# A change to a kernel

A Trainium2 kernel in Tile. Each change is traced through the code before it is run; then its result is given, and at the end why.

## The inputs

From the reference program:

~~~python
D_MODEL = 2048
BATCH = 1
SEQ = 256
DEPTH = 1
DEC_BATCH = 8
DEC_SEQ = 8
PAST_LEN = 2048
PAGE_SIZE = 128
MIX_WIDTH = D_MODEL
LRU_WIDTH = MIX_WIDTH // 2
LRU_BLOCKS = 8
LRU_BLOCK = LRU_WIDTH // LRU_BLOCKS
CONV_WIDTH = 4
LRU_C = 8.0
RWKV_WIDTH = MIX_WIDTH - LRU_WIDTH
RWKV_HEAD = 64
RWKV_HEADS = RWKV_WIDTH // RWKV_HEAD
DECAY_LORA = 64
A_LORA = 64
G_LORA = 160
SHIFT_WIDTH = 3 * RWKV_WIDTH + DECAY_LORA + A_LORA + G_LORA
P_TOTAL = 2 * LRU_WIDTH + SHIFT_WIDTH
RWKV_SPLITS = [RWKV_WIDTH, 2 * RWKV_WIDTH, 3 * RWKV_WIDTH,
               3 * RWKV_WIDTH + DECAY_LORA, 3 * RWKV_WIDTH + DECAY_LORA + A_LORA]
DECAY_SCALE = math.exp(-0.5)
N_MEM = 256
X_HEADS = 4
X_HEAD_DIM = D_MODEL // X_HEADS
D_FF = 4 * D_MODEL
LN_EPS = 1e-5
GN_EPS = 64e-5
ALPHA = (2 * DEPTH) ** 0.25
BETA = (8 * DEPTH) ** -0.25
kernel_name = "hymba_rglru_rwkv7_memxattn_step"
~~~

The reference program's inputs, by name, type and shape:

~~~text
x_prompt: float32 [1, 256, 2048]
x_sample: float32 [8, 8, 2048]
mem_prompt: float32 [1, 256, 2048]
cache_mem_k: float32 [1, 8, 256, 4, 512]
cache_mem_v: float32 [1, 8, 256, 4, 512]
state_lru_h: float32 [1, 8, 1024]
state_lru_conv: float32 [1, 8, 3, 1024]
state_rwkv_S: float32 [1, 8, 16, 64, 64]
state_rwkv_shift: float32 [1, 8, 3360]
w_in: float32 [1, 2048, 5408]
lru_conv_w: float32 [1, 4, 1024]
lru_conv_b: float32 [1, 1024]
lru_wa: float32 [1, 8, 128, 128]
lru_ba: float32 [1, 1024]
lru_wx: float32 [1, 8, 128, 128]
lru_bx: float32 [1, 1024]
lru_L: float32 [1, 1024]
rwkv_mu: float32 [1, 3360]
rwkv_w0: float32 [1, 1024]
rwkv_w_up: float32 [1, 64, 1024]
rwkv_a0: float32 [1, 1024]
rwkv_a_up: float32 [1, 64, 1024]
rwkv_g_up: float32 [1, 160, 1024]
rwkv_k_k: float32 [1, 1024]
rwkv_k_a: float32 [1, 1024]
rwkv_r_k: float32 [1, 16, 64]
rwkv_ln_w: float32 [1, 1024]
rwkv_ln_b: float32 [1, 1024]
w_out: float32 [1, 2048, 2048]
ln1_g: float32 [1, 2048]
ln1_b: float32 [1, 2048]
xa_wq: float32 [1, 2048, 2048]
xa_wk: float32 [1, 2048, 2048]
xa_wv: float32 [1, 2048, 2048]
xa_wo: float32 [1, 2048, 2048]
ln2_g: float32 [1, 2048]
ln2_b: float32 [1, 2048]
mlp_w1: float32 [1, 2048, 8192]
mlp_w2: float32 [1, 8192, 2048]
ln3_g: float32 [1, 2048]
ln3_b: float32 [1, 2048]
~~~

## The kernel

This version passes the check below. Parts that the changes do not touch are left out, as marked.

~~~python
import math
from contextlib import ExitStack
import numpy as np
import concourse.bass as bass
import concourse.tile as tile
from concourse import mybir
F32 = mybir.dt.float32
F32R = mybir.dt.float32r
AF = mybir.ActivationFunctionType
ALU = mybir.AluOpType
AX = mybir.AxisListType
PSUM = bass.MemoryType.PSUM
DRAM = bass.MemoryType.DRAM
D = 2048
NTOK = 320
NP = 256
KT = 16
HD = 64
NPAIR = 8
ALPHA = 2.0 ** 0.25
DECAY = math.exp(-0.5)
LN_EPS = 1e-5
GN_EPS = 64e-5
XSCALE = 512 ** -0.5
LRU_C = 8.0
T_CODE = [24, 25, 26]
WIN_TILES = []
# ... lines 28 to 30 left out
def _groups(n, first):
    g, m = [], 0
    while m < n:
        s = first if m == 0 else 1
        g.append((m, s))
        m += s
    return g
G_IN = _groups(len(WIN_TILES), 4)
G_SQ = _groups(16, 4)
G_V = [(0, 4), (4, 4), (8, 4), (12, 4)]
G_1 = _groups(16, 1)
G_WO = [(0, 4), (4, 2)] + [(m, 1) for m in range(6, 16)]
C_ID, C_BO, C_ONE, C_ML, C_MU = 0, 128, 256, 384, 384 + 320
C_BM = C_MU + 256
C_MB = C_BM + 8
C_N = C_MB + 64
def _const_block():
# ... lines 48 to 54 left out
    same = (t[:, None] // 8 == t[None, :] // 8).astype(np.float32)
# ... lines 56 to 58 left out
    c[:, C_ML:C_ML + 320] = np.tile(ml.reshape(64, 320), (2, 1))
    c[:, C_MU:C_MU + 256] = np.tile(mu.reshape(64, 256), (2, 1))
    c[:, C_BM:C_BM + 8] = (p[:, None] % 64 // 8 == np.arange(8)[None, :])
    off = (t[:, None] // 32 == t[None, :] // 32) & (t[:, None] // 16 > t[None, :] // 16)
    c[:, C_MB:C_MB + 64] = np.tile(off, (2, 1))
    return c
VEC = {}
# ... lines 66 to 72 left out
NVEC = _n
DER = {}
# ... lines 75 to 79 left out
NDER = _n
NTMP = 18
NPB = 3
MARGIN = 0.3
QUEUE = 0.7
NKV = 8
TB = 80
class Sched:
    def __init__(self):
        self.clock = 0.0
        self.free = {"V": 0.0, "A": 0.0, "G": 0.0}
        self.tasks = []
        self.cur = None
        self.poll = lambda: None
# ... lines 94 to 120 left out
    def pick(self, n, costs):
        t = self.clock if self.cur is None else max(self.clock, self.cur.t)
        return min(costs, key=lambda e: max(self.free[e], t) + costs[e][0] + costs[e][1] * n)
    def dma(self, t=2.5):
        if self.cur is not None:
            self.cur.t = max(self.clock, self.cur.t) + t
    def add(self, gen, name=None, after=0.0, eng=None):
        self.tasks.append(Task(gen, name, self.clock + after, eng is None, eng))
    def run(self, gen, name=None):
        task = Task(gen, name, self.clock)
        self.tasks.append(task)
        self.step(task)
    def alive(self, name):
        return any(t.name == name for t in self.tasks)
    def step(self, task):
        prev, self.cur = self.cur, task
        task.t = max(task.t, self.clock)
        try:
            x = next(task.gen)
            task.pe = x == PE
            task.eng = x if x in self.free else None
            if isinstance(x, float):
                task.t = max(task.t, self.clock) + x
        except StopIteration:
            self.tasks.remove(task)
        self.cur = prev
# ... lines 147 to 164 left out
    def drain(self, upto=None, until=None):
        while self.tasks and (upto is None or self.alive(upto)) and not (until and until()):
            t = min(self.tasks, key=lambda t: t.t)
            if t.pe:
                self.clock = max(self.clock, t.t)
            self.step(t)
class Task:
    def __init__(self, gen, name, t, pe=True, eng=None):
        self.gen, self.name, self.t, self.pe, self.eng = gen, name, t, pe, eng
PE = "PE"
class Eng:
    def __init__(self, eng, e, sch):
        self._x = (eng, e, sch)
    def __getattr__(self, op):
        eng, e, sch = self._x
        f = getattr(eng, op)
        def call(*a, **k):
            r = f(*a, **k)
            sch.account(e, op, a, k)
            return r
        return call
class Stream:
    def __init__(self, nc, sch, A, tt, raw, hp, lp, srcs, ahead_load, ahead_conv):
        self.nc, self.sch, self.A, self.tt = nc, sch, A, tt
        self.raw, self.hp, self.lp = raw, hp, lp
        self.srcs = srcs
        self.al, self.ac = ahead_load, ahead_conv
        self.n_load = self.n_conv = 0
        self.r, self.c = {}, {}
        self.pend = []
        sch.poll = self.poll
    def poll(self, upto=None):
        while self.pend:
            k, t, h, l, when = self.pend[0]
            if when > self.sch.clock and (upto is None or k > upto):
                return
            self.pend.pop(0)
            cur, self.sch.cur = self.sch.cur, None
            self.tt(l, t, h.bitcast(F32), ALU.subtract)
            self.sch.cur = cur
    def load(self):
        k = self.n_load
        t = self.raw.tile([128, 1024], F32, name="wraw")
        self.nc.sync.dma_start(t, self.srcs[k])
        self.r[k] = t
        self.n_load += 1
    def conv(self):
        k = self.n_conv
        t = self.r.pop(k)
        h = self.hp.tile([128, 1024], F32R, name="wh")
        l = self.lp.tile([128, 1024], F32R, name="wl")
        cur, self.sch.cur = self.sch.cur, None
        self.A.copy(h, t)
        self.sch.cur = cur
        self.pend.append((k, t, h, l, self.sch.free["A"]))
        self.c[k] = (h, l)
        self.n_conv += 1
    def get(self, i):
        while self.n_load < min(len(self.srcs), i + 1 + self.al):
            self.load()
        while self.n_conv < min(self.n_load, i + 1 + min(i, self.ac)):
            self.conv()
        self.poll(i)
        return self.c.pop(i)
def body(ctx, tc, I, O):
    nc = tc.nc
    ctx.enter_context(tc.manual_schedule())
    sch = Sched()
    V, A, G, T = (Eng(e, n, sch) for e, n in ((nc.vector, "V"), (nc.scalar, "A"), (nc.gpsimd, "G"), (nc.tensor, "T")))
    mult, add, sub, mx = ALU.mult, ALU.add, ALU.subtract, ALU.max
    def cols(ap):
        n = 1
        for d in ap.shape[1:]:
            n *= d
        return n
    def copy(out, in_):
        if sch.pick(cols(out), {"V": (0.12, 1.06e-3), "A": (0.22, 0.75e-3)}) == "V":
            V.tensor_copy(out, in_)
        else:
            A.copy(out, in_)
    def tt(out, a, b, op):
        e = sch.pick(cols(out), {"V": (0.12, 1.06e-3), "G": (0.15, 2.1e-3)})
        (V if e == "V" else G).tensor_tensor(out, a, b, op=op)
    cst = ctx.enter_context(tc.tile_pool(name="cst", bufs=1))
    up = ctx.enter_context(tc.tile_pool(name="units", bufs=1))
    rawp = ctx.enter_context(tc.tile_pool(name="wraw", bufs=4))
    hp = ctx.enter_context(tc.tile_pool(name="wh", bufs=3))
    lp = ctx.enter_context(tc.tile_pool(name="wl", bufs=3))
    psp = ctx.enter_context(tc.tile_pool(name="ps", bufs=8, space=PSUM))
    drp = ctx.enter_context(tc.tile_pool(name="dr", bufs=1, space=DRAM))
    def ax():
        return psp.tile([128, 512], F32, name="ps")
    K = cst.tile([128, C_N], F32, name="K")
    W = cst.tile([128, NVEC], F32, name="W")
    E = cst.tile([128, NDER], F32, name="E")
    ident = K[:, C_ID:C_ID + 128]
    bones = K[:, C_BO:C_BO + 128]
    ones = K[:, C_ONE:C_ONE + 128]
    ML = K[:, C_ML:C_ML + 320].rearrange("p (c s) -> p c s", c=5)
    MU = K[:, C_MU:C_MU + 256].rearrange("p (c a t) -> p c a t", c=2, a=2)
    BM = K[:, C_BM:C_BM + 8]
    MB = K[:, C_MB:C_MB + 64]
    def vec(name, i, w=1):
        return W[:, VEC[name] + i:VEC[name] + i + w]
    def der(name, i=0, w=1):
        return E[:, DER[name] + i:DER[name] + i + w]
    sh_out = cst.tile([128, 27, 9], F32, name="sh_out")
    cv_out = cst.tile([128, 8, 9, 3], F32, name="cv_out")
    h_out = cst.tile([128, 8, 9], F32, name="h_out")
    srcs = []
    base = {}
    def reg(key, name, i0, n):
        base[key] = len(srcs)
        srcs.extend(I[name][i0 + i] for i in range(n))
# ... lines 279 to 290 left out
    def mm_piece(i, p, g, act, N, ps, after=None):
# ... lines 292 to 306 left out
    def mm_group(first, g, act, N, after=None):
        ps = [ax() for _ in range(g)]
        for p in range(2 * g):
            mm_piece(first + p, p, g, act, N, ps, after)
        return ps
    def linear(name, groups, act, N, epilogue, last=None):
        pos = base[name]
        for m0, g in groups:
            ps = mm_group(pos, g, act, N, last if (m0, g) == groups[-1] else None)
            pos += 2 * g
            for i in range(g):
                epilogue(m0 + i, ps[i])
    def unit(i, n=NTOK, dt=F32R):
        return up.tile([128, 4, n], dt, tag=f"u{i}", name=f"u{i}")
    class Act:
        def __init__(self, units, n=NTOK, prod=None):
            self.H = [None] * 4
            self.L = [None] * 4
            self.units, self.n, self.prod = units, n, prod
            self.made = 0
            self.ahead = 2
        def need(self, kt):
            if self.prod is not None:
                while self.made <= min(kt, KT - 1):
                    self.prod(self.made)
                    self.made += 1
        def _get(self, kt):
            q = kt // 4
            if self.H[q] is None:
                self.H[q] = self.units[2 * q](self.n)
                self.L[q] = self.units[2 * q + 1](self.n)
            return q, kt % 4
        def h(self, kt):
            q, r = self._get(kt)
            return self.H[q][:, r, :]
        def l(self, kt):
            q, r = self._get(kt)
            return self.L[q][:, r, :]
        def __call__(self, kt):
            return self.h(kt), self.l(kt)
        def put(self, kt, raw):
            h, l = self(kt)
            A.copy(h, raw)
            tt(l, raw, h.bitcast(F32), sub)
    U = [lambda n, i=i: unit(i, n) for i in range(12)]
    Yraw = [unit(8 + i, dt=F32) for i in range(4)]
    def yt(m):
        return Yraw[m // 4][:, m % 4, :]
# ... lines 355 to 371 left out
        V.tensor_scalar(t1, t0, 2.0, None, op0=add)
# ... lines 373 to 383 left out
        V.scalar_tensor_tensor(t3, t2, 2.0, t3, op0=mult, op1=add)
        V.tensor_scalar(der("sp8", 0, 8), t3, LRU_C, None, op0=mult)
        V.tensor_scalar(der("nsp8", 0, 8), t3, -LRU_C, None, op0=mult)
    mk = drp.tile([16, 128, NP], F32, name="mk")
    mv = drp.tile([128, 2, D], F32, name="mv")
    with ExitStack() as mx_ctx:
        tp = mx_ctx.enter_context(tc.tile_pool(name="tmp", bufs=NTMP))
        pp = mx_ctx.enter_context(tc.tile_pool(name="pair", bufs=NPB))
        p2 = mx_ctx.enter_context(tc.tile_pool(name="pair2", bufs=2))
        p1 = mx_ctx.enter_context(tc.tile_pool(name="one", bufs=1))
        def tmp(n=NTOK):
            return tp.tile([128, 352], F32, name="t")[:, :n]
        xr = {}
        def x_tile(kt):
            xr[kt] = t = tmp()
            nc.sync.dma_start(t, I["x"][kt // 2][:, kt % 2, :])
            if kt % 2 and st.n_load < 4:
                st.load()
            if kt == 7:
                nc.sync.dma_start(W, I["vecs"])
                nc.sync.dma_start(K, I["cst"])
        def x_prod(kt):
            while len(xr) < min(kt + 4, KT):
                x_tile(len(xr))
            X.put(kt, xr[kt])
            if kt == 12:
                sch.add(derive(), "der", 1.0)
        X = Act(U[0:8], prod=x_prod)
        x_tile(0)
        st.load()
        code = p1.tile([128, NTOK], F32, name="code")
        sg = p1.tile([128, 2, NTOK], F32, name="sg")
        d1 = p1.tile([128, NTOK], F32, name="d1")
        nc.gpsimd.memset(d1, 0.0)
        MS = 64 * 16 + 16
        bm = [drp.tile([45 * MS], F32, name=f"bm{i}") for i in range(2)]
        bx = [drp.tile([45 * MS], F32, name=f"bx{i}") for i in range(2)]
# ... lines 421 to 423 left out
        def blocks(t, h):
            return bass.AP(tensor=t.tensor, offset=t.offset + 4 * h * MS, ap=[[64, 64], [8 * MS, 5], [1, 64]])
        def diag(t):
            return bass.AP(tensor=t.tensor, offset=t.offset, ap=[[MS, 40], [64, 16], [1, 16]])
        def shifted(j, ps, out):
            ue = tmp(329)
# ... lines 430 to 434 left out
            dd = tmp(329)
            tt(dd[:, 0:328], ue[:, 0:328], ue[:, 1:329], sub)
            G.tensor_copy(sh_out[:, j, 0:1], ue[:, 256:257])
            G.tensor_copy(sh_out[:, j, 1:9], us[:, :, 8:9].rearrange("p b o -> p (b o)"))
# ... lines 439 to 443 left out
        def codes(i, ps):
            z = tmp()
            yield from shifted(24 + i, ps, z)
            yield
            if i == 0:
                A.activation(code[0:64], z[0:64], AF.Tanh)
                A.copy(code[64:128], z[64:128])
            else:
                o = sg[:, i - 1, :]
                A.activation(o, z, AF.Tanh, scale=0.5)
                yield
                V.tensor_scalar(o, o, 0.5, 0.5, op0=mult, op1=add)
        def starts(ap):
            return [ap[:, 0:NP].rearrange("p (c t) -> p c t", t=64)[:, :, 0],
                    ap[:, NP:NTOK].rearrange("p (b t) -> p b t", t=8)[:, :, 0]]
        def c5(ap):
            return ap.rearrange("p (c t) -> p c t", t=64)
        HS = (slice(0, 64), slice(64, 128))
        LW = {}
        def loras(p):
            LW[p] = p2.tile([128, 128], F32, name="lw")
            nc.sync.dma_start(LW[p], I["lora"][p, :, 0])
        def mm(o, a, b, start=True, stop=True):
            T.matmul(o, a, b, start=start, stop=stop, skip_group_check=True)
        def rwkv(p, zr, zk, zv):
            while sch.alive("codes"):
                yield 0.5
            lw = LW.pop(p)
            k2 = tmp()
            A.activation(k2, zk, AF.Square, scale=vec("kk", p))
            pw, pa = ax(), ax()
            T.matmul(pw[:, :NTOK], lw[0:64, :], code[0:64, :], start=True, stop=True)
# ... lines 476 to 480 left out
            A.activation(wi, th, AF.Exp, scale=0.5 * DECAY, bias=der("pdec"))
            ta, km = th, tmp()
            A.activation(ta, pa[:, :NTOK], AF.Tanh, scale=0.5, bias=der("a0h", p))
            A.activation(km, ta, AF.Identity, scale=der("ka2", p), bias=der("ka1", p))
            for a, b in zip(starts(d1), starts(w)):
                G.tensor_copy(a, b)
                G.memset(b, 0.0)
# ... lines 488 to 491 left out
            G.tensor_scalar(ta, ta, 0.5, 0.5, op0=mult, op1=add)
            V.tensor_mul(km, zk, km)
            rk = tmp()
            V.scalar_tensor_tensor(rk, zr, vec("rk", p), km, op0=mult, op1=mult)
            kk = k2
            V.tensor_scalar(kk, pn[:, :NTOK], 1e-24, None, op0=mx)
            yield PE
            pb = ax()
            T.matmul(pb[:, :NTOK], bones, rk, start=True, stop=True)
            A.activation(kk, kk, AF.Sqrt)
            yield
            bv = pp.tile([128, NTOK], F32, name="bv")
            V.tensor_mul(bv, zv, pb[:, :NTOK])
            P, Pi = rk, w
            V.tensor_tensor_scan(P, w, d1, 0.0, op0=mult, op1=add)
            V.reciprocal(kk, kk)
            V.scalar_tensor_tensor(kk, zk, vec("kk", p), kk, op0=mult, op1=mult)
            yield
            tt(wi, wi, kk, mult)
            tt(kk, kk, ta, mult)
            AR = pp.tile([128, 5, 2, 64], F32, name="AR")
            BK = p1.tile([128, 5, 2, 64], F32, name="BK")
            sch.cur.t -= 1.6
            V.reciprocal(Pi, P)
            V.tensor_mul(BK[:, :, 1, :], c5(km), c5(Pi))
            V.scalar_tensor_tensor(BK[:, :, 0, :], c5(kk), -1.0, c5(Pi), op0=mult, op1=mult)
            V.tensor_mul(AR[:, :, 0, :], c5(P), c5(wi))
            yield PE
            pm = ax()
            for c in range(5):
                for h in HS:
                    mm(pm[h, c * 64:c * 64 + 64], AR[h, c, 0, :], BK[h, c, 0, :])
            M1 = pp.tile([128, 5, 64], F32, name="M1")
            V.tensor_mul(M1, pm[:, :NTOK].rearrange("p (c s) -> p c s", c=5), ML)
            inv = {}
            sch.add(invert(p, M1, inv), ("inv", p), 1.5)
            tt(AR[:, :, 1, :], c5(P), c5(zr), mult)
            PT = pp.tile([128, 12], F32, name="PT")
            G.tensor_copy(PT[:, 0:4], c5(P)[:, 0:4, 63])
            G.tensor_copy(PT[:, 4:12], P[:, NP:NTOK].rearrange("p (b t) -> p b t", t=8)[:, :, 7])
            yield PE
            pt = ax()
            for c in range(4):
                for h in HS:
                    for a in range(2):
                        mm(pt[h, (c * 2 + a) * 64:(c * 2 + a) * 64 + 64], BK[h, c, a, :], ident[h, h])
            BT = pp.tile([128, 4, 2, 64], F32, name="BT")
            yield
            copy(BT, pt.rearrange("p (c a j) -> p c a j", c=4, a=2))
            yield PE
            pv = ax()
            for c in range(4):
                for h in HS:
                    mm(pv[h, c * 64:c * 64 + 64], zv[h, c * 64:c * 64 + 64], ident[h, h])
            VT = pp.tile([128, 4, 64], F32, name="VT")
            yield
            copy(VT, pv[:, :256].rearrange("p (c i) -> p c i", c=4))
            yield PE
            pn1 = ax()
            for c in range(4):
                for h in HS:
                    mm(pn1[h, c * 64:c * 64 + 64], BK[h, c, 0, :], AR[h, c, 1, :])
            N1 = pp.tile([128, 4, 64], F32, name="N1")
            yield
            V.tensor_mul(N1, pn1[:, :256].rearrange("p (c s) -> p c s", c=4),
                         MU[:, 0:1, 1, :].to_broadcast([128, 4, 64]))
            yield PE
            pk2 = ax()
            for c in range(4):
                for h in HS:
                    mm(pk2[h, c * 128:c * 128 + 128], BK[h, c, 1, :], AR[h, c, :, :])
            MN = pp.tile([128, 4, 2, 64], F32, name="MN")
            yield
            V.tensor_mul(MN, pk2.rearrange("p (c a t) -> p c a t", c=4, a=2),
                         MU[:, 0:1].to_broadcast([128, 4, 2, 64]))
            yield PE
            G4 = pp.tile([128, 2, 2, 64], F32, name="G4")
            B4 = pp.tile([128, 2, 64], F32, name="B4")
            UV = pp.tile([128, 2, 64], F32, name="UV")
            p4 = []
            for i, h in enumerate(HS):
                p4.append(ax())
                mm(p4[i][:, 0:128], BK[h, 4, :, :], AR[h, 4, :, :])
                mm(p4[i][:, 128:192], BK[h, 4, :, :], ident[h, h])
                mm(p4[i][64:128, 192:256], zv[h, 256:320], ident[h, h])
            yield
            for i in range(2):
                V.tensor_mul(G4[:, i], p4[i][:, 0:128].rearrange("p (a t) -> p a t", a=2), MU[:, 1])
                copy(B4[:, i], p4[i][:, 128:192])
                copy(UV[64:128, i], p4[i][64:128, 192:256])
            while sch.alive(("rwkv", p - 2)):
                yield 1.0
            lg = p2.tile([128, 2, 128], F32, name="lg")
            nc.sync.dma_start(lg, I["lora"][p, :, 1:3])
            S0 = p2.tile([128, 8, 64], F32, name="S0")
            nc.sync.dma_start(S0, I["S0"][p])
            while "XT" not in inv:
                yield 1.0
            XT = inv["XT"]
            smp = {}
            sch.add(sample(p, S0, AR, XT, G4, B4, UV, PT, smp), ("smp", p))
            yield PE
            po = ax()
            S = None
            for c in range(4):
                pr = ax()
                for h in HS:
                    if c:
                        mm(pr[h, 0:64], AR[h, c, 0, :], S[h, :], True, False)
                    mm(pr[h, 0:64], MN[h, c, 0, :], VT[h, c, :], not c, True)
                R = p2.tile([128, 64], F32, name="R")
                copy(R, pr[:, 0:64])
                if c:
                    ts_ = p2.tile([128, 64], F32, name="ts")
                    G.tensor_scalar(ts_, S, PT[:, c:c + 1], None, op0=mult)
                yield PE
                for h in HS:
                    mm(pr[h, 64:128], XT[h, c, :], R[h, :])
                Uc = p2.tile([128, 64], F32, name="U")
                copy(Uc, pr[:, 64:128])
                yield PE
                for h in HS:
                    mm(pr[h, 128:192], BT[h, c, 0, :], Uc[h, :], True, False)
                    mm(pr[h, 128:192], BT[h, c, 1, :], VT[h, c, :], False, True)
                Sn = p2.tile([128, 64], F32, name="S")
                if c:
                    V.scalar_tensor_tensor(Sn, pr[:, 128:192], PT[:, c:c + 1], ts_, op0=mult, op1=add)
                else:
                    V.tensor_scalar(Sn, pr[:, 128:192], PT[:, 0:1], None, op0=mult)
                for h in HS:
                    q = po[h, c * 64:c * 64 + 64]
                    if c:
                        mm(q, S[h, :], AR[h, c, 1, :], True, False)
                    mm(q, Uc[h, :], N1[h, c, :], not c, False)
                    mm(q, VT[h, c, :], MN[h, c, 1, :], False, True)
                S = Sn
# ... lines 628 to 630 left out
            A.copy(o[:, :NP], po[:, :NP])
            while "po" not in smp:
                yield 1.0
            A.copy(o[:, NP:NTOK], smp["po"][:, 0:64])
            yield PE
            pmn = ax()
# ... lines 637 to 649 left out
            yield
            tt(o, o, q, mult)
            G.tensor_scalar(o, o, vec("lnw", p), vec("lnb", p), op0=mult, op1=add)
            tt(o, o, bv, add)
            yield PE
            pg = ax()
            T.matmul(pg[:, :NTOK], lg[:, 0, :], sg[:, 0, :], start=True, stop=False)
            T.matmul(pg[:, :NTOK], lg[:, 1, :], sg[:, 1, :], start=False, stop=True)
            V.tensor_mul(yt(8 + p), o, pg[:, :NTOK])
        def invert(p, M1, res):
            b = p % 2
# ... lines 661 to 664 left out
            Mp = p1.tile([40, 16, 16], F32, name="Mp")
            Xp = p1.tile([40, 16, 16], F32, name="Xp")
            tt = p1.tile([40, 64], F32, name="tt")
# ... lines 668 to 670 left out
            Mb = p1.tile([128, 5, 64], F32, name="Mb")
# ... lines 672 to 686 left out
            Xn = p1.tile([128, 5, 64], F32, name="Xn")
# ... lines 688 to 690 left out
            XT = p2.tile([128, 5, 64], F32, name="XT")
# ... lines 692 to 694 left out
            Q = [slice(32 * g, 32 * g + 32) for g in range(4)]
            pz = ax()
            for c in range(5):
                for g in range(4):
                    k = 32 * (g % 2)
                    mm(pz[Q[g], c * 32:c * 32 + 32], Mb[Q[g], c, k:k + 32], XT[Q[g], c, k:k + 32])
            Z = p1.tile([128, 5, 32], F32, name="Z")
            copy(Z, pz[:, 0:160].rearrange("p (c s) -> p c s", c=5))
# ... lines 703 to 709 left out
            for g in range(4):
                k = 32 * (g % 2)
                V.tensor_add(XT[Q[g], :, k:k + 32], XT[Q[g], :, k:k + 32],
                             px[Q[g], 0:160].rearrange("p (c s) -> p c s", c=5))
            V.transpose(Xn.rearrange("p c s -> p (c s)"), XT.rearrange("p c s -> p (c s)"))
            yield PE
            pz = ax()
            for c in range(5):
                for g in (0, 2):
                    mm(pz[Q[g], c * 32:c * 32 + 32], M1[Q[g + 1], c, 0:32], XT[Q[g + 1], c, 32:64])
            Z = p1.tile([128, 5, 32], F32, name="Z")
            for g in (0, 2):
# ... lines 722 to 728 left out
            for g in (0, 2):
                copy(XT[Q[g], :, 32:64], px[Q[g], 0:160].rearrange("p (c s) -> p c s", c=5))
            yield
            res["XT"] = XT
        def sample(p, S0, AR, XT, G4, B4, UV, PT, res):
            lo = HS[1]
            RO = p1.tile([128, 2, 2, 64], F32, name="RO")
            ro = []
            for i, h in enumerate(HS):
                ro.append(ax())
                for b in range(8):
                    mm(ro[i][lo, b * 16:b * 16 + 16], S0[h, b, :], AR[h, 4, :, b * 8:b * 8 + 8])
            yield
            for i in range(2):
                copy(RO[lo, i].rearrange("p a (b t) -> p a b t", t=8),
                              ro[i][lo, 0:128].rearrange("p (b a t) -> p a b t", a=2, t=8))
            yield PE
            pr = ax()
            for i, h in enumerate(HS):
                mm(pr[h, 0:64], RO[lo, i, 0, :], ident[lo, lo], True, False)
                mm(pr[h, 0:64], G4[lo, i, 0, :], UV[lo, i, :], False, True)
            R = p1.tile([128, 64], F32, name="R4")
            copy(R, pr[:, 0:64])
            yield PE
            for i, h in enumerate(HS):
                pu = ax()
                mm(pu[0:64, 0:64], XT[h, 4, :], R[h, :])
                copy(UV[0:64, i], pu[0:64, 0:64])
            yield
            um = [p1.tile([128, 8, 64], F32, name=f"um{i}") for i in range(2)]
            for i in range(2):
                tt(um[i], UV[:, i:i + 1, :].to_broadcast([128, 8, 64]),
                                BM.unsqueeze(2).to_broadcast([128, 8, 64]), mult)
            sch.cur.t -= 2.0
            yield PE
            po = ax()
            for i, h in enumerate(HS):
                o = po[h, 0:64]
                mm(o, UV[:, i, :], G4[:, i, 1, :], True, False)
                mm(o, ident[lo, lo], RO[lo, i, 1, :], False, True)
            res["po"] = po
            yield 1.5
            yield PE
            pu = ax()
            for i, h in enumerate(HS):
                mm(pu[h, :], B4[:, i, :], um[i].rearrange("p b i -> p (b i)"))
            yield
            V.tensor_add(S0, S0, pu.rearrange("p (b i) -> p b i", b=8))
            yield
            tt(S0, S0, PT[:, 4:12].unsqueeze(2).to_broadcast([128, 8, 64]), mult)
            nc.gpsimd.dma_start(O["Ss"][p], S0)
        lru = {}
        def lru_load(i):
            if i < 8:
                lru["w", i] = p2.tile([128, 2, 128], F32, name="lruw")
                nc.sync.dma_start(lru["w", i], I["lru_w"][i])
        def lru_task(i, ue):
# ... lines 786 to 814 left out
            A.activation(a, r, AF.Exp, scale=der("nsp8", i))
            A.activation(ta, r, AF.Tanh, scale=der("sp8", i))
            A.activation(r, a, AF.Square)
            yield
            V.scalar_tensor_tensor(r, r, 1.0, ta, op0=add, op1=mult)
            yield
            A.activation(r, r, AF.Sqrt, scale=0.25)
            yield
            tt(r, r, ti, mult)
            a0 = a[:, NP:NTOK].rearrange("p (b t) -> p b t", t=8)[:, :, 0]
            r0 = r[:, NP:NTOK].rearrange("p (b t) -> p b t", t=8)[:, :, 0]
            t8 = p1.tile([128, 8], F32, name="t8")
            tt(t8, a0, vec("h0", 8 * i, 8), mult)
            tt(r0, r0, t8, add)
            G.memset(a0, 0.0)
            yield
            h = ta
            V.tensor_tensor_scan(h, a, r, 0.0, op0=mult, op1=add)
            nc.gpsimd.tensor_copy(h_out[:, i, 0:1], h[:, 255:256])
            nc.gpsimd.tensor_copy(h_out[:, i, 1:9], h[:, NP:NTOK].rearrange("p (b t) -> p b t", t=8)[:, :, 7])
            while ("u", i) not in lru:
                yield 1.0
            u = lru.pop(("u", i))
# ... lines 838 to 841 left out
            G.tensor_scalar(q, q, 0.044715, 1.0, op0=mult, op1=add)
            tt(q, q, u, mult)
            yield
            A.activation(q, q, AF.Tanh, scale=math.sqrt(2.0 / math.pi))
# ... lines 846 to 849 left out
        def on_win(m, ps):
            kind, i = WIN_TILES[m]
            if m == 3:
                sch.drain("der")
            if kind == "c":
                sch.run(codes(i, ps), "codes")
            elif kind in "rkv":
                t = tmp()
                g = shifted({"r": 0, "k": 8, "v": 16}[kind] + i, ps, t)
                if m < 4:
                    sch.run(g, "codes")
                else:
                    for _ in g:
                        pass
                z[kind, i] = t
                if kind == "v":
                    sch.drain(("rwkv", i - NPB))
                    sch.add(rwkv(i, z.pop(("r", i)), z.pop(("k", i)), z.pop(("v", i))), ("rwkv", i), 2.0)
                elif kind == "r":
                    loras(i)
            elif kind == "x":
                ue = tmp(347)
                us = ue[:, 259:347].rearrange("p (b t) -> p b t", t=11)
                A.copy(ue[:, 3:259], ps[:, :NP])
                A.copy(us[:, :, 3:11], ps[:, NP:NTOK].rearrange("p (b t) -> p b t", t=8))
                G.memset(ue[:, 0:3], 0.0)
                G.tensor_copy(us[:, :, 0:3], vec("cv", 24 * i, 24).rearrange("p (b t) -> p b t", t=3))
                sch.drain(("lru", i - 1))
                sch.add(lru_task(i, ue), ("lru", i), 1.0)
            else:
                u = tmp()
                A.copy(u, ps[:, :NTOK])
                lru["u", i] = u
        lru_load(0)
        def mem_prod(kt):
            t = tmp(NP)
            nc.sync.dma_start(t, I["mem"][kt // 4][:, kt % 4, :])
            Mm.put(kt, t)
        Mm = Act(U[0:8], NP, prod=mem_prod)
        linear("w_in", G_IN, X, NTOK, on_win, lambda kt: Mm.need(kt) if kt % 4 == 3 and kt < 15 else None)
        def on_k(m, ps):
            t = tmp(NP)
            A.copy(t, ps[:, :NP])
            nc.gpsimd.dma_start(mk[m], t)
            nc.gpsimd.dma_start(O["mem_k"][m], t)
# ... lines 895 to 902 left out
    def v_group(g, first, pool):
# ... lines 904 to 915 left out
        for m in range(2):
            t = pool.tile([128, 2, 256], F32, name=("pr", "prs", "prT", "prTs")[2 * (g % 2) + m])
# ... lines 918 to 921 left out
    class Norm:
        def __init__(self, pool, gname, bname, dt):
            self.d = dt
            self.s1 = pool.tile([128, NTOK], F32, name="s1", bufs=1)
            self.s2 = pool.tile([128, NTOK], F32, name="s2", bufs=1)
            self.cb = pool.tile([128, NTOK], F32, name="cb", bufs=1)
            self.pool, self.gn, self.bn = pool, gname, bname
            self.begun = False
        def at(self, m):
            return self.d[m // 4][:, m % 4, :]
        def sums(self, p, x, start):
            for j in range(4):
                T.matmul(p[32 * j:32 * j + 32, 0:TB], ones[:, 0:32], x[:, TB * j:TB * j + TB], start=start,
                         stop=not start, skip_group_check=True)
        def seen(self, m):
# ... lines 937 to 953 left out
            q = self.pool.tile([128, NTOK], F32, name="sq", bufs=2)
# ... lines 955 to 967 left out
        def add(self, m):
            sch.run(self.seen(m), self.gn if m < KT - 1 else None)
        def last(self, f):
            def g():
                while not self.begun:
                    yield 0.3
                yield "V"
                f(self.at(KT - 1))
            sch.add(g(), self.gn)
        def spread(self, x):
            o = ax()
            for j in range(4):
                T.matmul(o[:, TB * j:TB * j + TB], K[:, C_ML + 128 * j:C_ML + 128 * j + 128], x,
                         start=True, stop=True, skip_group_check=True)
            return o[:, :NTOK]
        def finish(self):
            mean, var, rs = (self.cb[:, TB * i:TB * i + TB] for i in range(3))
            A.activation(mean, self.p1[:, 0:TB], AF.Copy, scale=1.0 / D)
            V.tensor_tensor(var, mean, mean, op=mult)
            V.scalar_tensor_tensor(var, self.p2[:, 0:TB], 1.0 / D, var, op0=mult, op1=sub)
            yield PE
            self.mean = self.spread(mean)
            A.activation(rs, var, AF.Sqrt, bias=der("eps"))
            V.reciprocal(rs, rs)
            yield PE
            self.rstd = self.spread(rs)
        def out(self, m, pool=False):
            d = self.at(m)
            if m == 0:
# ... lines 997 to 1008 left out
        def make(m):
            while sch.alive(name):
                yield 0.3
            d = nm.at(m)
            V.tensor_sub(d, d, nm.mean)
            V.tensor_mul(d, d, nm.rstd)
            yield "A"
            A.activation(d, d, AF.Identity, scale=vec(nm.gn, m), bias=vec(nm.bn, m))
            A.copy(Xa.h(m), d)
            yield "G"
            G.tensor_tensor(Xa.l(m), d, Xa.h(m).bitcast(F32), op=sub)
        for m in range(KT):
            sch.add(make(m), (name, m), sch.free["V"] - sch.clock, "V")
    def dtiles():
        return [unit(8 + i, dt=F32) for i in range(4)]
    rp = ctx.enter_context(tc.tile_pool(name="runits", bufs=1, reuse_waits="tile"))
    RU = [lambda n, i=i: rp.tile([128, 4, n], F32R, tag=f"r{i}", name=f"r{i}") for i in range(8)]
    with ExitStack() as c:
        wp = c.enter_context(tc.tile_pool(name="n1", bufs=2, reuse_waits="tile"))
        sp = c.enter_context(tc.tile_pool(name="soft", bufs=1, reuse_waits="tile"))
        cp = c.enter_context(tc.tile_pool(name="cache", bufs=NKV, reuse_waits="tile"))
        Y = Act(RU, prod=lambda kt: Y.put(kt, yt(kt)))
        def ahead(act):
            for kt in range(KT):
                act.need(kt)
                sch.cur.t = min(sch.free["A"], sch.free["V"])
                yield
        xres = {}
        def res_load(k):
            xres[k] = wp.tile([128, NTOK], F32, name="rs")
            nc.gpsimd.dma_start(xres[k], I["x"][k // 2][:, k % 2, :])
# ... lines 1040 to 1046 left out
        def fill(upto):
            while len(ring) < min(upto, len(order)) and (len(ring) < NKV or len(ring) - NKV in spent):
                h, w, b = order[len(ring)]
                t = cp.tile([128, 1024], F32, name="kv")
# ... lines 1051 to 1059 left out
        def release(h, w, b0=-1, b1=-1):
            spent.update(range(18 * h + 9 * w + 1 + b0, 18 * h + 9 * w + 2 + b1))
            fill(len(order))
        def prefetch():
            for n in range(NKV):
                fill(n + 1)
                yield 8.0
        sch.add(prefetch(), None, 4.0)
        n1 = Norm(wp, "g1", "b1", dtiles())
        def on_out(m, ps):
            if m < KT - 1:
                V.scalar_tensor_tensor(n1.at(m), xres[m], ALPHA, ps[:, :NTOK], op0=mult, op1=add)
            else:
                V.tensor_add(n1.at(m), n1.at(m), ps[:, :NTOK])
            n1.add(m)
            if m == KT - 2:
                n1.last(lambda d: V.scalar_tensor_tensor(d, xres[m + 1], ALPHA, n1.cb, op0=mult, op1=sub))
            if m + 2 < KT:
                res_load(m + 2)
# ... lines 1079 to 1085 left out
        def softmax(ps, pr, nm):
            mxt = sp.tile([128, 8], F32, name=nm)
# ... lines 1088 to 1099 left out
        def loaded(i):
            while len(ring) <= i or ready[i] > sch.clock:
                yield 0.5
        def split_keys(h):
            yield from loaded(18 * h)
            yield "A"
            kh, kl = (x[:, :1024].rearrange("p (a t) -> p a t", a=4) for x in KV[:2])
            kt_ = ring[18 * h]
            A.copy(kh, kt_)
            yield
            tt(kl, kt_, kh.bitcast(F32), sub)
            release(h, 0)
        def attend_prompt(h, q):
# ... lines 1113 to 1132 left out
            pr = sp.tile([128, 2, 256], F32, name="pr")
# ... lines 1134 to 1147 left out
            prT = sp.tile([128, 2, 256], F32R, name="prT")
            A.copy(prT, pt.rearrange("p (m t) -> p m t", m=2))
            yield
            prL = sp.tile([128, 2, 256], F32R, name="pr")
# ... lines 1152 to 1169 left out
        def attend_sample(h, q):
# ... lines 1171 to 1181 left out
            pr = sp.tile([128, 2, 256], F32, name="prs")
# ... lines 1183 to 1190 left out
            prT = sp.tile([128, 2, 256], F32, name="prTs")
            A.copy(prT, pt.rearrange("p (m t) -> p m t", m=2))
            yield PE
            for g2 in range(2):
# ... lines 1195 to 1201 left out
                av = sp.tile([128, 512], F32, name="av", bufs=1)
# ... lines 1203 to 1217 left out
        KV = []
        def on_q(m, ps):
# ... lines 1220 to 1224 left out
            qp = sp.tile([128, NP], F32R, name="qp", bufs=6)
            qs = sp.tile([128, NTOK - NP], F32, name="qs", bufs=6)
# ... lines 1227 to 1236 left out
        def at_need(kt):
            if kt == 12:
                sch.drain()
        At.prod = at_need
        n2 = Norm(wp, "g2", "b2", dtiles())
        def residual(d, m, x, op):
            V.scalar_tensor_tensor(d, X1.h(m).bitcast(F32), ALPHA, x, op0=mult, op1=op)
            V.scalar_tensor_tensor(d, X1.l(m).bitcast(F32), ALPHA, d, op0=mult, op1=add)
        def on_wo(m, ps):
            if m < KT - 1:
                residual(n2.at(m), m, ps[:, :NTOK], add)
            else:
                V.tensor_add(n2.at(m), n2.at(m), ps[:, :NTOK])
            n2.add(m)
            if m == KT - 2:
                n2.last(lambda d: residual(d, m + 1, n2.cb, sub))
# ... lines 1253 to 1265 left out
    with ExitStack() as c:
        hb = c.enter_context(tc.tile_pool(name="hid", bufs=1, reuse_waits="tile"))
        wp = c.enter_context(tc.tile_pool(name="n3", bufs=2, reuse_waits="tile"))
        HU = [lambda n, i=i: hb.tile([128, 4, n], F32R, name=f"h{i}") for i in range(8)]
        n3 = None
        for ch in range(4):
            H = Act(U[0:8] if ch % 2 == 0 else HU)
            def hidden(m, ps):
                r = wp.tile([128, NTOK], F32, name="r1", bufs=4)
                A.activation(r, ps[:, :NTOK], AF.Relu)
                yield "G"
                G.tensor_tensor(r, r, r, op=mult)
                yield "A"
                A.copy(H.h(m), r)
                yield "V"
                V.tensor_sub(H.l(m), r, H.h(m).bitcast(F32))
            def on_1(m, ps):
                sch.run(hidden(m, ps), ("h", m))
            H.prod = lambda kt: sch.drain(("h", kt))
            H.ahead = 0
            def on_2(m, ps):
                a = n3.at(m)
                p = ps[:, :NTOK]
                if ch == 0:
                    t = wp.tile([128, NTOK], F32, name="rs")
# ... lines 1291 to 1306 left out
def _pieces(w, groups):
    out = []
    for m0, g in groups:
        s = w[:, m0 * 128:(m0 + g) * 128].reshape(2 * g, 8 // g, 128, g * 128)
        out.append(s.transpose(0, 2, 1, 3).reshape(2 * g, 128, 1024))
    return np.concatenate(out, 0)
def _cols(v):
    return np.ascontiguousarray(v.reshape(-1, 128).T)
# ... lines 1315 to 1325 left out
    tiles = {"x": 0, "g": 1024, "r": base, "k": base + 1024, "v": base + 2048}
# ... lines 1327 to 1336 left out
    lo = np.zeros((8, 128, 3, 128), f)
# ... lines 1338 to 1355 left out
    def put(name, x):
        v[:, VEC[name]:VEC[name] + x.shape[1]] = x
# ... lines 1358 to 1372 left out
_OUTS = {"y": (16, 128, NTOK), "mem_k": (16, 128, NP), "mem_v": (128, 2, D), "lru_h": (128, 8, 9),
# ... lines 1374 to 1387 left out
def kernel(**inputs):
    import concourse.bacc as _bacc
    from concourse.bass_utils import run_bass_kernel_spmd as _run
    arrays = _layout({k: np.asarray(v) for k, v in inputs.items()})
    nc = _bacc.Bacc("TRN2", target_bir_lowering=False, num_devices=1)
    I = {k: nc.dram_tensor("in_" + k, x.shape, mybir.dt.from_np(x.dtype), kind="ExternalInput").ap()
         for k, x in arrays.items()}
    O = {k: nc.dram_tensor("out_" + k, s, F32, kind="ExternalOutput").ap() for k, s in _OUTS.items()}
    with tile.TileContext(nc) as tc, ExitStack() as ctx:
        body(ctx, tc, I, O)
    r = _run(nc, [{"in_" + k: x for k, x in arrays.items()}], core_ids=[0])
    return _unlayout({k: r.results[0]["out_" + k] for k in _OUTS})
~~~

## The check

Each version is built for the chip and then run in the instruction-level simulator with its race detector on. The run must end, and the outputs must be finite and agree with the reference within bounds. A version can fail by a data race, a semaphore race, a deadlock, NaN or inf, wrong values, a read of memory that it has not written, or a refusal by the build. The simulator fills memory that was never written with NaN and refuses most reads of bytes that still belong to an earlier tile. Tile gives a tile its slot at its first write; tiles of one tag take their slots in the order in which the code first writes them, while other ready work may be reordered; a deadlock over slots is found when the kernel is built.

## Change 1, to the kernel above

~~~diff
--- before.py
+++ after.py
@@ -411,6 +411,8 @@
         X = Act(U[0:8], prod=x_prod)
         x_tile(0)
         st.load()
+        for kt in range(1, 4):
+            x_tile(kt)
         code = p1.tile([128, NTOK], F32, name="code")
         sg = p1.tile([128, 2, NTOK], F32, name="sg")
         d1 = p1.tile([128, NTOK], F32, name="d1")
@@ -460,6 +462,9 @@
             return ap.rearrange("p (c t) -> p c t", t=64)
         HS = (slice(0, 64), slice(64, 128))
         LW = {}
+        bk_used = set()
+        def both(ap):
+            return ap.rearrange("p a s -> p (a s)")
         def loras(p):
             LW[p] = p2.tile([128, 128], F32, name="lw")
             nc.sync.dma_start(LW[p], I["lora"][p, :, 0])
@@ -489,7 +494,7 @@
             pn = ax()
             T.matmul(pn[:, :NTOK], bones, k2, start=True, stop=True)
             yield
-            G.tensor_scalar(ta, ta, 0.5, 0.5, op0=mult, op1=add)
+            G.tensor_scalar(ta, ta, -0.5, -0.5, op0=mult, op1=add)
             V.tensor_mul(km, zk, km)
             rk = tmp()
             V.scalar_tensor_tensor(rk, zr, vec("rk", p), km, op0=mult, op1=mult)
@@ -510,17 +515,20 @@
             tt(wi, wi, kk, mult)
             tt(kk, kk, ta, mult)
             AR = pp.tile([128, 5, 2, 64], F32, name="AR")
+            while p and p - 1 not in bk_used:
+                yield 0.5
             BK = p1.tile([128, 5, 2, 64], F32, name="BK")
             sch.cur.t -= 1.6
             V.reciprocal(Pi, P)
-            V.tensor_mul(BK[:, :, 1, :], c5(km), c5(Pi))
-            V.scalar_tensor_tensor(BK[:, :, 0, :], c5(kk), -1.0, c5(Pi), op0=mult, op1=mult)
+            for i, h in enumerate(HS):
+                tt(BK[h, :, 1 - i, :], c5(kk[h]), c5(Pi[h]), mult)
+                tt(BK[h, :, i, :], c5(km[h]), c5(Pi[h]), mult)
             V.tensor_mul(AR[:, :, 0, :], c5(P), c5(wi))
             yield PE
             pm = ax()
             for c in range(5):
-                for h in HS:
-                    mm(pm[h, c * 64:c * 64 + 64], AR[h, c, 0, :], BK[h, c, 0, :])
+                for i, h in enumerate(HS):
+                    mm(pm[h, c * 64:c * 64 + 64], AR[h, c, 0, :], BK[h, c, 1 - i, :])
             M1 = pp.tile([128, 5, 64], F32, name="M1")
             V.tensor_mul(M1, pm[:, :NTOK].rearrange("p (c s) -> p c s", c=5), ML)
             inv = {}
@@ -529,58 +537,49 @@
             PT = pp.tile([128, 12], F32, name="PT")
             G.tensor_copy(PT[:, 0:4], c5(P)[:, 0:4, 63])
             G.tensor_copy(PT[:, 4:12], P[:, NP:NTOK].rearrange("p (b t) -> p b t", t=8)[:, :, 7])
-            yield PE
+            while sch.alive(("rwkv", p - 2)):
+                yield 1.0
+            yield PE
+            BT = p2.tile([128, 4, 128], F32, name="BT")
+            UV = p2.tile([128, 4, 2, 64], F32, name="UV")
+            GM = p2.tile([128, 2, 4, 2, 64], F32, name="GM")
             pt = ax()
             for c in range(4):
-                for h in HS:
-                    for a in range(2):
-                        mm(pt[h, (c * 2 + a) * 64:(c * 2 + a) * 64 + 64], BK[h, c, a, :], ident[h, h])
-            BT = pp.tile([128, 4, 2, 64], F32, name="BT")
-            yield
-            copy(BT, pt.rearrange("p (c a j) -> p c a j", c=4, a=2))
+                mm(pt[:, c * 128:c * 128 + 128], both(BK[:, c]), ident)
+            yield
+            copy(BT, pt.rearrange("p (c x) -> p c x", c=4))
             yield PE
             pv = ax()
             for c in range(4):
                 for h in HS:
                     mm(pv[h, c * 64:c * 64 + 64], zv[h, c * 64:c * 64 + 64], ident[h, h])
-            VT = pp.tile([128, 4, 64], F32, name="VT")
-            yield
-            copy(VT, pv[:, :256].rearrange("p (c i) -> p c i", c=4))
-            yield PE
-            pn1 = ax()
-            for c in range(4):
-                for h in HS:
-                    mm(pn1[h, c * 64:c * 64 + 64], BK[h, c, 0, :], AR[h, c, 1, :])
-            N1 = pp.tile([128, 4, 64], F32, name="N1")
-            yield
-            V.tensor_mul(N1, pn1[:, :256].rearrange("p (c s) -> p c s", c=4),
-                         MU[:, 0:1, 1, :].to_broadcast([128, 4, 64]))
-            yield PE
-            pk2 = ax()
-            for c in range(4):
-                for h in HS:
-                    mm(pk2[h, c * 128:c * 128 + 128], BK[h, c, 1, :], AR[h, c, :, :])
-            MN = pp.tile([128, 4, 2, 64], F32, name="MN")
-            yield
-            V.tensor_mul(MN, pk2.rearrange("p (c a t) -> p c a t", c=4, a=2),
-                         MU[:, 0:1].to_broadcast([128, 4, 2, 64]))
+            yield
+            for i, h in enumerate(HS):
+                copy(UV[h, :, i, :], pv[h, :256].rearrange("p (c i) -> p c i", c=4))
+            for i, h in enumerate(HS):
+                yield PE
+                pg = ax()
+                for c in range(4):
+                    mm(pg[:, c * 128:c * 128 + 128], both(BK[h, c]), AR[h, c, :, :])
+                yield
+                V.tensor_mul(GM[:, i], pg.rearrange("p (c a t) -> p c a t", c=4, a=2),
+                             MU[:, 0:1].to_broadcast([128, 4, 2, 64]))
             yield PE
             G4 = pp.tile([128, 2, 2, 64], F32, name="G4")
             B4 = pp.tile([128, 2, 64], F32, name="B4")
-            UV = pp.tile([128, 2, 64], F32, name="UV")
+            UV4 = pp.tile([128, 2, 64], F32, name="UV4")
             p4 = []
             for i, h in enumerate(HS):
                 p4.append(ax())
                 mm(p4[i][:, 0:128], BK[h, 4, :, :], AR[h, 4, :, :])
                 mm(p4[i][:, 128:192], BK[h, 4, :, :], ident[h, h])
-                mm(p4[i][64:128, 192:256], zv[h, 256:320], ident[h, h])
-            yield
-            for i in range(2):
+                mm(p4[i][h, 192:256], zv[h, 256:320], ident[h, h])
+            yield
+            for i, h in enumerate(HS):
                 V.tensor_mul(G4[:, i], p4[i][:, 0:128].rearrange("p (a t) -> p a t", a=2), MU[:, 1])
                 copy(B4[:, i], p4[i][:, 128:192])
-                copy(UV[64:128, i], p4[i][64:128, 192:256])
-            while sch.alive(("rwkv", p - 2)):
-                yield 1.0
+                copy(UV4[h, i], p4[i][h, 192:256])
+            bk_used.add(p)
             lg = p2.tile([128, 2, 128], F32, name="lg")
             nc.sync.dma_start(lg, I["lora"][p, :, 1:3])
             S0 = p2.tile([128, 8, 64], F32, name="S0")
@@ -589,41 +588,39 @@
                 yield 1.0
             XT = inv["XT"]
             smp = {}
-            sch.add(sample(p, S0, AR, XT, G4, B4, UV, PT, smp), ("smp", p))
+            sch.add(sample(p, S0, AR, XT, G4, B4, UV4, PT, smp), ("smp", p))
             yield PE
             po = ax()
             S = None
             for c in range(4):
                 pr = ax()
-                for h in HS:
+                for i, h in enumerate(HS):
                     if c:
                         mm(pr[h, 0:64], AR[h, c, 0, :], S[h, :], True, False)
-                    mm(pr[h, 0:64], MN[h, c, 0, :], VT[h, c, :], not c, True)
+                    mm(pr[h, 0:64], GM[h, i, c, 0, :], UV[h, c, i, :], not c, True)
                 R = p2.tile([128, 64], F32, name="R")
                 copy(R, pr[:, 0:64])
                 if c:
                     ts_ = p2.tile([128, 64], F32, name="ts")
                     G.tensor_scalar(ts_, S, PT[:, c:c + 1], None, op0=mult)
                 yield PE
-                for h in HS:
-                    mm(pr[h, 64:128], XT[h, c, :], R[h, :])
-                Uc = p2.tile([128, 64], F32, name="U")
-                copy(Uc, pr[:, 64:128])
+                for h, o in zip(HS, HS[::-1]):
+                    mm(pr[o, 64:128], XT[h, c, :], R[h, :])
+                for i, o in enumerate(HS[::-1]):
+                    copy(UV[o, c, i, :], pr[o, 64:128])
                 yield PE
-                for h in HS:
-                    mm(pr[h, 128:192], BT[h, c, 0, :], Uc[h, :], True, False)
-                    mm(pr[h, 128:192], BT[h, c, 1, :], VT[h, c, :], False, True)
+                for i, h in enumerate(HS):
+                    mm(pr[h, 128:192], BT[:, c, 64 * i:64 * i + 64], UV[:, c, i, :])
                 Sn = p2.tile([128, 64], F32, name="S")
                 if c:
                     V.scalar_tensor_tensor(Sn, pr[:, 128:192], PT[:, c:c + 1], ts_, op0=mult, op1=add)
                 else:
                     V.tensor_scalar(Sn, pr[:, 128:192], PT[:, 0:1], None, op0=mult)
-                for h in HS:
+                for i, h in enumerate(HS):
                     q = po[h, c * 64:c * 64 + 64]
                     if c:
                         mm(q, S[h, :], AR[h, c, 1, :], True, False)
-                    mm(q, Uc[h, :], N1[h, c, :], not c, False)
-                    mm(q, VT[h, c, :], MN[h, c, 1, :], False, True)
+                    mm(q, UV[:, c, i, :], GM[:, i, c, 1, :], not c, True)
                 S = Sn
                 yield PE
             nc.gpsimd.dma_start(O["Sp"][p], S)
@@ -731,29 +728,26 @@
             yield
             res["XT"] = XT
         def sample(p, S0, AR, XT, G4, B4, UV, PT, res):
-            lo = HS[1]
-            RO = p1.tile([128, 2, 2, 64], F32, name="RO")
-            ro = []
-            for i, h in enumerate(HS):
-                ro.append(ax())
-                for b in range(8):
-                    mm(ro[i][lo, b * 16:b * 16 + 16], S0[h, b, :], AR[h, 4, :, b * 8:b * 8 + 8])
-            yield
-            for i in range(2):
-                copy(RO[lo, i].rearrange("p a (b t) -> p a b t", t=8),
-                              ro[i][lo, 0:128].rearrange("p (b a t) -> p a b t", a=2, t=8))
+            RO = p1.tile([128, 2, 64], F32, name="RO")
+            ro = ax()
+            for b in range(8):
+                for h in HS:
+                    mm(ro[h, b * 16:b * 16 + 16], S0[h, b, :], AR[h, 4, :, b * 8:b * 8 + 8])
+            yield
+            copy(RO.rearrange("p a (b t) -> p a b t", t=8),
+                 ro[:, 0:128].rearrange("p (b a t) -> p a b t", a=2, t=8))
             yield PE
             pr = ax()
             for i, h in enumerate(HS):
-                mm(pr[h, 0:64], RO[lo, i, 0, :], ident[lo, lo], True, False)
-                mm(pr[h, 0:64], G4[lo, i, 0, :], UV[lo, i, :], False, True)
+                mm(pr[h, 0:64], RO[h, 0, :], ident[h, h], True, False)
+                mm(pr[h, 0:64], G4[h, i, 0, :], UV[h, i, :], False, True)
             R = p1.tile([128, 64], F32, name="R4")
             copy(R, pr[:, 0:64])
             yield PE
-            for i, h in enumerate(HS):
-                pu = ax()
-                mm(pu[0:64, 0:64], XT[h, 4, :], R[h, :])
-                copy(UV[0:64, i], pu[0:64, 0:64])
+            for h, o in zip(HS, HS[::-1]):
+                mm(pr[o, 64:128], XT[h, 4, :], R[h, :])
+            for i, o in enumerate(HS[::-1]):
+                copy(UV[o, i], pr[o, 64:128])
             yield
             um = [p1.tile([128, 8, 64], F32, name=f"um{i}") for i in range(2)]
             for i in range(2):
@@ -765,7 +759,7 @@
             for i, h in enumerate(HS):
                 o = po[h, 0:64]
                 mm(o, UV[:, i, :], G4[:, i, 1, :], True, False)
-                mm(o, ident[lo, lo], RO[lo, i, 1, :], False, True)
+                mm(o, ident[h, h], RO[h, 1, :], False, True)
             res["po"] = po
             yield 1.5
             yield PE
@@ -849,7 +843,7 @@
         z = {}
         def on_win(m, ps):
             kind, i = WIN_TILES[m]
-            if m == 3:
+            if m == 4:
                 sch.drain("der")
             if kind == "c":
                 sch.run(codes(i, ps), "codes")
~~~

### Trace

1. The hunks in order.
 - `x_tile(1..3)` moves ahead of the `p1` tiles (tags `t`, `wraw`).
 - `bk_used` and `both` are new names.
 - The `ta` affine becomes -0.5, -0.5.
 - A gate precedes `BK`. The two `BK` halves are filled per head with swapped slots, and `pm` reads slot `1 - i`.
 - `BT`, `UV`, `GM` (`p2`, 2 bufs) replace `BT`, `VT`, `N1`, `MN` (`pp`, 3 bufs), and the `p - 2` wait moves up.
 - The old `UV` becomes `UV4`; `p4` puts v in half `h`.
 - The chunk loop uses K=128 products, and U goes to the opposite half.
 - `sample` uses one `ro` bank, `RO[128,2,64]`, and `pr[o, 64:128]` in place of `pu`.
 - The `der` drain moves from m 3 to m 4.

2. Loads. `x_tile(0)` and `st.load()` give n_load 1; kt 1 gives 2; kt 2 gives none; kt 3 gives 3, against 4 `wraw` slots. `x_prod(0)` has `while len(xr) < min(kt + 4, KT)`, which formerly issued the same three tiles in the same order. Nothing is loaded twice, because `len(xr)` is already 4.

3. Sign. Is negated `ta` read elsewhere? `km` takes its Identity activation of `ta` before the in-place affine, and `wi * kk` is emitted before `kk * ta`. The printed lines then read `ta` only in `tt(kk, kk, ta, mult)`. The old code multiplied `kk` by -1.0 when forming `BK`; the new one carries the minus in `ta`. The product is the same, -kk·a·Pi.

4. Slots of `BK`. For i=0, `BK[0:64, :, 1]` is b and slot 0 is k. For i=1, slot 0 is b and slot 1 is k. `pm` uses `1 - i`: slot 1 for head 0, slot 0 for head 1, so b both times. All 640 columns on both halves are written. Inputs and output of each `tt` start in the same quadrant (0 or 64), and all are SBUF, so GpSimd is legal too.

5. Transposed orders. `both(BK[h, c])` is 128 columns (a s), so output partitions 0-63 are slot 0 and 64-127 slot 1. Head 0 gets k in 0-63 and b in 64-127; head 1 gets b low and k high. Thus `GM[h, i, c, 0]` is the k part at the head's own half, matching `UV[h, c, i]`, which holds v. U is written to `UV[o, c, i]`, the opposite half, where the b rows are. `pt` writes `[x, j] = BK[j, x]`, so `BT[:, c, 64i:64i+64]` has the same row order as `UV[:, c, i]`. The K=128 product therefore equals the old pair of products. `pt` and `pg` each fill 4·128 = 512 fp32, one bank exactly.

6. Masks. Old N1 used `MU[:, 0:1, 1, :]`, MN used `MU[:, 0:1]`. `GM` applies the latter to all rows; `_const_block` tiles `mu` over both halves, so b rows with a=1 get the N1 mask. The b, a=0 block is computed and never read.

7. Does `UV` get read unwritten? At c=0, v is in `UV[h, 0..3, i]` from the `pv` copies; `UV[o, 0, i]` is copied from `pr[o, 64:128]` before `BT` reads `UV[:, 0, i]`. At c=2 and c=3 the same order holds. In `sample`, `UV4[h, i]` is v and `UV[o, i]` is written before `um` reads all 128 rows. No read precedes its write.

8. PSUM accumulation. For c=0, `q` starts with `start=not c`, true. For c=3, `S` starts and the K=128 product adds. Groups in one bank and quadrant are closed before the next starts, and the heads occupy quadrants 0-1 and 2-3, so a start's clearing of the bank's bits, which the Trainium skill's PSUM page limits to the written quadrants, harms none.

9. Row tiles. `mm(pr[o, 64:128], XT[h...], R[h])` sends row tile 0 into quadrants 2-3, which row tile 64 wrote just before at columns 0:64. The PSUM page warns of two row tiles writing one bank and quadrant together. Could these overlap? Both need `R`, and `copy(R, pr[:, 0:64])` must wait for both earlier writers, so they are separated. Between the two XT products the quadrants differ. The later `pr[h, 128:192]` needs `UV`, copied from both. In `po`, the 64-row `S` product is followed by a 128-row product that uses the same rows of the array, so these are not disjoint row tiles. In `p4[i]` every product stays on row tile `h`, and `pg` uses one bank per head.

10. Slots. Could `BK` (1 buf) be rewritten while p-1 still has reads to emit? The gate `p - 1 not in bk_used` holds it, and `bk_used.add(p)` follows the `p4` products, the last reads of `BK`. `BT`, `UV`, `GM` of p are first written after `alive(("rwkv", p - 2))` is false; their last readers are inside that task, and `sample` receives `UV4`, not `UV`. `lg` and `S0` are still behind the moved wait.

11. Can the gates circle? rwkv p waits for p-1 to pass `p4`; p-1 waits for p-3, which `sch.drain(("rwkv", i - NPB))` finished before p was added. The waits only point backward, and each float yield raises `t`, letting others step. While held, p keeps roughly `zr`, `zv`, `kk`, `w`, `wi`, `km`, `rk`, the same tmps it kept before; p-1 proceeds without needing p.

12. Space and banks. `pp` loses 3·6144 = 18432 bytes; `p2` gains 2·8192 and loses 512; `RO` halves. The total shrinks. In `sample`, `pr` now stays live over a yield, but `ro` fell from two banks to one and the `pu` pair is gone, so its peak does not rise.

13. `m == 4` drain. Who reads `E` earlier? Tiles under m<4 of kinds r, k, v run `shifted` like the codes at m 0-2, which began without the drain. `rwkv`, which reads `der`, needs r, k and v tiles, and its task is added only at a v tile; `lru_task` reads it too and is added only at an x tile. `derive`, `shifted` and the tile order are left out in part; the printed `if m < 4` branch shows nothing needing `E` at m 3.

14. Names. `o` is rebound to a slice inside the chunk loop, then used as a tile in `A.copy(o[:, :NP], ...)`; its definition is in left-out lines 628-630 or earlier. Of those three, the diff's context shows two, `yield PE` and the `Sp` store, leaving one line; no printed rwkv line before the loop defines `o`. That is consistent with a definition after the loop. `i` and `q` are likewise rebound; `q` was already rebound by the old loop.

15. Weighing: no fault followed to failure. The riskiest new access is the cross-half `pr[o, 64:128]` product and copy, closed by its dependence on `R` and by the slot swap in `BK`. The residue is the unseen `o` line and the later drain. The forecast is a pass.

Verdict before the run: it passes the check (chance of passing: 84 in 100).

### Result

The version passed the check.

## Why change 1 passed

A near version failed with a data race:

~~~text
PsumBankConflict: PSUM bank conflict (core 0): PE WRITE(ps_1625) and the earlier PE WRITE(ps_1625) both use PSUM bank 4, partitions 0-31, and nothing orders them: the earlier instruction is PE instruction #838 and engine PE is only synchronized with PE instructions through #808. PSUM collision: two Tensor Engine matmuls from different row tiles (stationary operands at SBUF partitions 0 and 64, tiling mode 64x64) write the same PSUM bank quadrant (partitions 0-63 and 0-63) without ordering. The PE array runs different row tiles of one tiling mode concurrently; on trn2 this is NRT error 1004 (PSUM_COLLISION) at 4 or more fp32 columns per matmul and silently wrong sums at 1-2 columns.
[cut]
~~~

From that version to this one (the hunks that bear on the fault; 7 others are left out):

~~~diff
--- before.py
+++ after.py
@@ -520,12 +521,13 @@
             sch.cur.t -= 1.6
             V.reciprocal(Pi, P)
-            V.tensor_mul(BK[:, :, 1, :], c5(km), c5(Pi))
-            V.scalar_tensor_tensor(BK[:, :, 0, :], c5(kk), -1.0, c5(Pi), op0=mult, op1=mult)
+            for i, h in enumerate(HS):
+                tt(BK[h, :, 1 - i, :], c5(kk[h]), c5(Pi[h]), mult)
+                tt(BK[h, :, i, :], c5(km[h]), c5(Pi[h]), mult)
             V.tensor_mul(AR[:, :, 0, :], c5(P), c5(wi))
             yield PE
             pm = ax()
             for c in range(5):
-                for h in HS:
-                    mm(pm[h, c * 64:c * 64 + 64], AR[h, c, 0, :], BK[h, c, 0, :])
+                for i, h in enumerate(HS):
+                    mm(pm[h, c * 64:c * 64 + 64], AR[h, c, 0, :], BK[h, c, 1 - i, :])
             M1 = pp.tile([128, 5, 64], F32, name="M1")
             V.tensor_mul(M1, pm[:, :NTOK].rearrange("p (c s) -> p c s", c=5), ML)
@@ -594,5 +598,5 @@
                     if c:
                         mm(pr[h, 0:64], AR[h, c, 0, :], S[h, :], True, False)
-                    mm(pr[h, 0:64], GM[LO, i, c, 0, :], UV[LO, c, i, :], not c, True)
+                    mm(pr[h, 0:64], GM[h, i, c, 0, :], UV[h, c, i, :], not c, True)
                 R = p2.tile([128, 64], F32, name="R")
                 copy(R, pr[:, 0:64])
@@ -601,15 +605,16 @@
                     G.tensor_scalar(ts_, S, PT[:, c:c + 1], None, op0=mult)
                 yield PE
-                for i, h in enumerate(HS):
-                    mm(pr[0:64, 64 + 64 * i:128 + 64 * i], XT[h, c, :], R[h, :])
-                copy(UV[0:64, c], pr[0:64, 64:192].rearrange("p (h i) -> p h i", h=2))
+                for h, o in zip(HS, HS[::-1]):
+                    mm(pr[o, 64:128], XT[h, c, :], R[h, :])
+                for i, o in enumerate(HS[::-1]):
+                    copy(UV[o, c, i, :], pr[o, 64:128])
                 yield PE
                 for i, h in enumerate(HS):
-                    mm(pr[h, 192:256], BT[:, c, 64 * i:64 * i + 64], UV[:, c, i, :])
+                    mm(pr[h, 128:192], BT[:, c, 64 * i:64 * i + 64], UV[:, c, i, :])
                 Sn = p2.tile([128, 64], F32, name="S")
                 if c:
-                    V.scalar_tensor_tensor(Sn, pr[:, 192:256], PT[:, c:c + 1], ts_, op0=mult, op1=add)
+                    V.scalar_tensor_tensor(Sn, pr[:, 128:192], PT[:, c:c + 1], ts_, op0=mult, op1=add)
                 else:
-                    V.tensor_scalar(Sn, pr[:, 192:256], PT[:, 0:1], None, op0=mult)
+                    V.tensor_scalar(Sn, pr[:, 128:192], PT[:, 0:1], None, op0=mult)
                 for i, h in enumerate(HS):
                     q = po[h, c * 64:c * 64 + 64]
~~~

The likeliest break was a Tensor Engine bank conflict. The deciding rule is stated by the PSUM page and by the message: matmuls from different row tiles of one tiling mode must not write one bank and quadrant unordered.

The printed hunks of the near version show two pairs of that shape. `mm(pr[0:64, 64 + 64 * i:128 + 64 * i], XT[h, c, :], R[h, :])` takes operands at partitions 0 and 64, and both products land in partitions 0-63. From c=1, the product on `AR[0:64]`/`S[0:64]` and the one on `GM[LO, ...]` also meet in `pr[0:64, 0:64]`, taking `LO`, whose definition is not printed, as the upper half, since U is copied to `UV[0:64, c]`. The message (row tiles 0 and 64, mode 64x64, partitions 0-63) fits either; the `XT` pair is likely, since it is already emitted at c=0.

Here `mm(pr[o, 64:128], XT[h, c, :], R[h, :])` sends the two heads to opposite halves, and `GM[h, ...]` with `UV[h, ...]` keeps each head on its own row tile. An `XT` product does enter quadrants that the other row tile wrote, but it reads `R`, and `copy(R, pr[:, 0:64])` waits for both writers. `sample` is ordered likewise through `R4`. Swapping the `BK` slots by head makes the crossed U rows match b in `BT` and `GM`, so the values stay right.

On a chip. No chip run of this version is shown, and a pass in the simulator leaves that open.

The trace in hindsight. The forecast was right. Step 9 decided it: it raised the row-tile conflict and closed it with `copy(R, pr[:, 0:64])`. Step 5's row order closed the value risk.

Recounted: `pp` loses 3·6144 = 18432 bytes, `p2` gains 16384 less 512, and `RO` falls from 1024 to 512 bytes.

Step 9 treats the chunk loop, `po`, `p4` and `pg` but not `sample`'s `pr`; the same dependence, through `R4`, covers it. Step 13 rested on left-out parts of `derive` and `shifted`, and step 14 on one unseen line defining `o`. The pass settles both doubts for the simulator. Step 6 leaned on the printed tiling of `mu`.

To carry over. When half-height matmuls are re-aimed at other PSUM partitions, list each product's operand start partition and output quadrants per bank. Where two row tiles of one tiling mode meet in one bank and quadrant, find what orders them, for instance a data dependence through a copy that waits for the earlier product, as `R` here, or an explicit drain.
